# A change to a kernel

A Trainium2 kernel in raw Bass. Each change is traced through the code before it is run; then its result is given, and at the end why.

## The inputs

From the reference program:

~~~python
D_MODEL = 1024
BATCH = 1
SEQ = 512
DEPTH = 1
HEAD_DIM = 64
RWKV_HEADS = D_MODEL // HEAD_DIM
RWKV_WIDTH = RWKV_HEADS * HEAD_DIM
DECAY_LORA = 64
AAA_LORA = 64
GATE_LORA = 160
RWKV_COLS = 3 * RWKV_WIDTH + DECAY_LORA + AAA_LORA + GATE_LORA
GN_EPS = 64e-5
ATTN_PAIRS = ((128, 1), (512, 4), (2048, 16))
ATTN_GROUPS = 3
ATTN_HEADS_PER_GROUP = 4
ATTN_HEADS = ATTN_GROUPS * ATTN_HEADS_PER_GROUP
ATTN_WIDTH = ATTN_HEADS * HEAD_DIM
N_BRANCHES = 2
IN_COLS = RWKV_COLS + 3 * ATTN_WIDTH + N_BRANCHES * D_MODEL
D_FF = 2816
RMS_EPS = 1e-6
NEG_INF = -1e30
DEPTH_2 = 2
CTX_LEN = 256
GRID_W = 64
Q_BLOCK = 128
ROPE_THETA = 10000.0
EPS = 1e-6
MLA_HEADS = 6
MLA_Q_RANK = 256
MLA_KV_RANK = 128
MLA_NOPE = 64
MLA_ROPE = 32
MLA_V = 64
MLA_WIDTH = MLA_HEADS * MLA_V
GQA_HEADS = 6
GQA_KV_HEADS = 2
GQA_HEAD_DIM = 64
GQA_WIDTH = GQA_HEADS * GQA_HEAD_DIM
CONV_CH = 256
CONV_K = 31
MIX_WIDTH = MLA_WIDTH + GQA_WIDTH + CONV_CH
L_MLA_KV = 0
L_MLA_KR = L_MLA_KV + MLA_KV_RANK
def setup_inputs(seed=0):
    out = dict(first_inputs(seed))
    for name, value in second_inputs(seed + 1).items():
        if name != "x":
            out[name + "_2"] = value
    return out
def setup_inputs(seed=0):
    import zlib
    import numpy as np
    out = dict(_drawn_inputs(seed))
    spreads = {}
    factors = {'b_gate': 4.732,
     'rwkv_w2': 8.0,
     'rwkv_a0': 5.392,
     'rwkv_ln_b': 8.0,
     'attn_q_norm': 8.0,
     'attn_k_norm': 8.0,
     'ctx_2': 7.542,
     'c_ctx_2': 2.899,
     'norm_w_2': 8.0,
     'b_mod_2': 6.935,
     'mla_q_norm_2': 8.0,
     'mla_w_uq_2': 3.855,
     'mla_kv_norm_2': 8.0,
     'gqa_q_norm_2': 8.0,
     'gqa_k_norm_2': 8.0,
     'conv_dw_b_2': 8.0,
     'conv_ln_w_2': 8.0,
     'conv_ln_b_2': 8.0,
     'conv_pw_b_2': 8.0}
    for name, (base, spread) in spreads.items():
        noise = np.random.default_rng([zlib.crc32(name.encode()), seed]).standard_normal(out[name].shape)
        drawn = base * np.exp(spread * noise) if base else spread * noise
        out[name] = __import__('jax').numpy.asarray(drawn.astype(out[name].dtype))
    for name, factor in factors.items():
        out[name] = (out[name] * factor).astype(out[name].dtype)
    return out
~~~

## The kernel

This version passes the check below. Parts that the changes do not touch are left out, as marked.

~~~python
from contextlib import ExitStack
import itertools
import numpy as np
import concourse.bass as bass
from concourse import mybir
F32 = mybir.dt.float32
F32R = mybir.dt.float32r
I32 = mybir.dt.int32
ACT = mybir.ActivationFunctionType
ALU = mybir.AluOpType
AX = mybir.AxisListType.X
P = 128
D = 1024
T = 512
TC = 256
TT = T + TC
KT = D // P
# ... lines 18 to 24 left out
RW_HEADS = D // HD
PAIRS = RW_HEADS // 2
W_LORA, A_LORA, G_LORA = 64, 64, 160
RW_COLS = 3 * D + W_LORA + A_LORA + G_LORA
# ... lines 29 to 44 left out
KB = TT // P
MOD_TILES = 3 * D // P
# ... lines 47 to 49 left out
FFN_OUT_LOOPS = KT // 2
LORA_BLOCKS = 3
ROUND_ORDER = "SSSSS" + 12 * "M" + "S"
ATT_BLOCKS = 3 * (AT_TILES - 2)
MERGE_BLOCKS = 4 * KT
OUT_BLOCKS = KT
WIN2 = ["ca0", "cg0", "ca1", "cg1", "mq0", "mq1", "mkv", "kr", "gk", "gv", "gq0", "gq1", "gq2"]
# ... lines 57 to 63 stand in the diff
for step in SMALL2:
    SMALL2_AT[step] = PW0
    PW0 += 2 if step[0] == "q" else 1
SMALL2_BLOCKS = -(-PW0 // UNITS)
PW0 = SMALL2_BLOCKS * UNITS
V0 = PW0 + 4
def columns():
    out, at = {}, 0
# ... lines 72 to 85 left out
COL = columns()
def rope_tables(dim):
    r = dim // 2
    half = r // 2
    freqs = (np.float32(ROPE_THETA) ** (-np.arange(half, dtype=np.float32) / np.float32(half))).astype(np.float32)
    t = np.arange(T)
    cos, sin, partner = np.zeros((dim, T), np.float32), np.zeros((dim, T), np.float32), np.zeros(dim, int)
    for d in range(dim):
        pos = (t // GRID_W if d < r else t % GRID_W).astype(np.float32)
        ang = pos * freqs[d % half]
        first = d % r < half
        cos[d] = np.cos(ang)
        sin[d] = np.sin(ang) * (-1 if first else 1)
        partner[d] = d + half if first else d - half
# ... lines 100 to 108 left out
    before = (s < c).astype(np.float32)
    upto = (s <= c).astype(np.float32)
    after = (s > c).astype(np.float32)
# ... lines 112 to 153 left out
class Steps:
    def __init__(self, counter, names, times=1):
        self.sem, self.base, self.names, self.times, self.next = counter.sem, counter.total, list(names), times, 0
        self.index = {n: k for k, n in enumerate(self.names)}
        assert len(self.index) == len(self.names)
        counter.total += len(self.names) * times
    def at(self, name, i=0):
        return self.sem, self.base + self.index[name] + 1 + i * len(self.names)
    def before(self, name, i):
        assert self.base + self.index[name] + 1 > len(self.names), "a wait below one"
# ... lines 164 to 166 left out
    def inc(self, name):
        assert self.names[self.next % len(self.names)] == name, (self.names[self.next % len(self.names)], name)
        self.next += 1
        return self.sem, 1
class Stage:
    def __init__(self, k, blocks, pe=(), act=(), dve=(), times=1):
        self.k, self.b0, self.times = k, k.blocks, times
        self.entry = {"pe": (k.pe.sem, k.pe.total), "act": (k.act.sem, k.act.total), "dve": (k.dve.sem, k.dve.total)}
        self.pe, self.act, self.dve = Steps(k.pe, pe, times), Steps(k.act, act, times), Steps(k.dve, dve, times)
        k.blocks += blocks * times
    def enter(self, eng, mine):
        for name, (sem, count) in self.entry.items():
            if count:
                eng.wait_ge(sem, count)
        if mine != "pe" and self.b0:
            eng.wait_ge(self.k.blocks_used, self.b0)
def block_kernel(nc, xT, ctxT, vec, square, first, levels, trig, lora, wstream, outT):
    nblocks = wstream.shape[0]
    with ExitStack() as ctx:
# ... lines 186 to 196 left out
        const_in, first_in, levels_in, lora_in, vec_in, ctx_in, trig_in, sin_in, out_done = (
            sem(n) for n in ("const_in", "first_in", "levels_in", "lora_in", "vec_in", "ctx_in", "trig_in", "sin_in", "out_done"))
        tensor_ready, vector_ready = sem("tensor_ready"), sem("vector_ready")
        filled = sem("filled")
        at = [-(-nc.sbuf_base // 64) * 64]
# ... lines 202 to 209 left out
        VEC = fixed("VEC", [P, COL["total"]])
# ... lines 211 to 214 left out
        at[0] = max(at[0], shared_at + 4 * SC["total"])
        TRIG = nc.alloc_sbuf_tensor_at("TRIG", [P, SC["total"]], F32, offset=shared_at)
        EPS, TABLE = fixed("EPS", [P, 2]), fixed("TABLE", [P, 2])
# ... lines 218 to 221 left out
        CROOT = 2 * KB + 2
        ROOTN = fixed("ROOTN", [P, CROOT + 2 * (TC // P)])
        MX2, NM2, DEN2 = (fixed(n, [P, 4 * KB]) for n in ("MX2", "NM2", "DEN2"))
        at[0] = -(-at[0] // 64) * 64
        arena0 = at[0]
        arena = nc.sbuf_usable_end - arena0
        def place(name, shape, offset, dt=F32):
            size = int(np.prod(shape[1:])) * 4
            assert offset + size <= arena, (name, offset + size, arena)
            return nc.alloc_sbuf_tensor_at(name, shape, dt, offset=arena0 + offset)
        class Area:
            def __init__(self, at):
                self.at = at
            def __call__(self, name, shape, dt=F32):
                t = place(name, shape, self.at, dt)
# ... lines 237 to 239 left out
        bank = [psum[i // 2][:, i % 2, :] for i in range(8)]
        two_banks = [psum[i][:, :, :].rearrange("p a n -> p (a n)") for i in range(4)]
        col = lambda name, i=0, rows=slice(0, P): VEC[rows, bass.ds(COL[name] + i, 1)]
        eye, ones, heads = SQC[:, 0:P], SQC[:, P:2 * P], SQC[:, 2 * P:3 * P]
        HALVES = slice(0, UNITS // 2 * P), slice(UNITS // 2 * P, UNITS * P)
        def round_block(act, q, i=0, nb=0):
# ... lines 246 to 248 left out
            for z, half in enumerate(HALVES):
                if q == 0 and z == 1:
                    act.wait_ge(second_in, 16)
                act.activation(WHI[:, q % 2, half], RAW[:, q % 2, half], ACT.Copy).then_inc(rounded, 1)
        def tile_of(t, slot, u, m=P):
            return t[:, slot, u * P:u * P + m]
        def product(pe, out, slot, units, hi, lo, last, ready=None, second=None):
            mm = None
            for n, (u, kt) in enumerate(units):
# ... lines 258 to 274 left out
        class Norm:
            def __init__(self, hf, *groups):
                self.hf, self.groups = hf, groups
                self.blocks = [(g, b) for g, grp in enumerate(groups) for b in range(grp[1] // P)]
                self.order = [(g, t) for t in range(KT) for g in range(len(groups))]
                dve = ["first", "both", "rstd"] + [f"h{g}_{t}" for g, t in self.order[:2]]
                for k_, (g, t) in enumerate(self.order):
                    dve += [f"lo{g}_{t}"] + [f"h{g2}_{t2}" for g2, t2 in self.order[k_ + 2:k_ + 3]]
                self.st = Stage(k, 0, ("early", "sum", "spread"), ["std"] + [f"hi{g}_{t}" for g, t in self.order], dve)
        TOKENS = [(0, b) for b in range(BLOCKS)]
        CTX_TOKENS = [(0, b) for b in range(TC // P)]
        def token_sums(pe, blocks, out, src):
            for m, (g, b) in enumerate(blocks):
# ... lines 288 to 295 left out
        def both_sums(dve, st, w, early, late):
            dve.wait_ge(*st.pe.at("early"))
            dve.tensor_copy(ROOTN[:, 0:w], early[:, 0:w]).then_inc(*st.dve.inc("first"))
            dve.wait_ge(*st.pe.at("sum"))
            dve.wait_ge(*st.dve.at("first"))
            dve.tensor_tensor(ROOTN[:, 0:w], ROOTN[:, 0:w], late[:, 0:w], ALU.add).then_inc(*st.dve.inc("both"))
        def spread_roots(pe, blocks):
            for m, (g, b) in enumerate(blocks):
                mm = pe.matmul(bank[7 - g][:, b * P:(b + 1) * P], ROOTN[:, 2 * m:2 * m + 1].to_broadcast([P, P]), eye, start=True, stop=True)
            return mm
        def token_roots(act, blocks, sums):
            sums = ROOTN if sums is None else sums
            return act.activation(ROOTN[:, 0:2 * len(blocks)], sums[:, 0:2 * len(blocks)], ACT.Sqrt, scale=1.0 / D, bias=EPS[:, 0:1])
        def norm_scalar(act, nm, rounds={}):
# ... lines 310 to 313 left out
            for k_, (g, t) in enumerate(nm.order):
# ... lines 315 to 319 left out
                if shift:
                    ins = act.activation(hi(t), src, ACT.Identity, bias=shift(t))
# ... lines 322 to 324 left out
        def norm_vector(dve, nm, early, late):
# ... lines 326 to 330 left out
            dve.reciprocal(ROOTN[:, 0:w], ROOTN[:, 0:w]).then_inc(*st.dve.inc("rstd"))
# ... lines 332 to 341 left out
            for k_, (g, t) in enumerate(nm.order):
# ... lines 343 to 345 left out
                if shift:
                    ins = dve.scalar_tensor_tensor(out=lo(t), in0=src, scalar=shift(t), in1=high, op0=ALU.add, op1=ALU.subtract)
# ... lines 348 to 352 left out
        def context_sums(pe, out, src):
            return token_sums(pe, CTX_TOKENS, out, src)
        def context_spread(pe, out):
            for m in range(TC // P):
                mm = pe.matmul(out[:, m * P:(m + 1) * P], ROOTN[:, CROOT + 2 * m:CROOT + 2 * m + 1].to_broadcast([P, P]), eye, start=True, stop=True)
            return mm
        def context_hi(act, st, l, hf, ts):
            for t in ts:
                act.wait_ge(*st.dve.at(f"ch{t}"))
                act.activation(H2C[0][:, t, :], hf[:, t % 4, 0:TC], ACT.Identity, bias=MOD[:, l * MOD_TILES + t, 1:2]).then_inc(*st.act.inc(f"chi{t}"))
        def context_lo(dve, st, l, hf, spread):
            dve.wait_ge(*st.pe.at("cspread"))
            def scaled(t):
                if t >= 4:
                    dve.wait_ge(*st.dve.at(f"clo{t - 4}"))
                dve.scalar_tensor_tensor(out=hf[:, t % 4, 0:TC], in0=XC[:, t, :], scalar=MG[:, t, 1:2], in1=spread[:, 0:TC], op0=ALU.mult,
# ... lines 369 to 371 left out
            for t in range(KT):
                dve.wait_ge(*st.act.at(f"chi{t}"))
                dve.scalar_tensor_tensor(out=H2C[1][:, t, :], in0=hf[:, t % 4, 0:TC], scalar=MOD[:, l * MOD_TILES + t, 1:2], in1=H2C[0][:, t, :].bitcast(F32),
                                         op0=ALU.add, op1=ALU.subtract).then_inc(*st.dve.inc(f"clo{t}"))
# ... lines 376 to 379 left out
        def context_his():
            return [f"chi{t}" for t in range(KT)]
        def context_los():
            out = ["ch0", "ch1"]
            for t in range(KT):
                out += [f"clo{t}"] + [f"ch{t + 2}"] * (t + 2 < KT)
            return out
        class FFN:
            def __init__(self, norm_col, updates):
                self.gain, self.updates = norm_col, updates
# ... lines 390 to 395 stand in the diff
                self.squares = SQ_LATE if updates else SQ_FIRST
                self.zero = Stage(k, 0, (), (), ("zero",))
# ... lines 398 to 404 stand in the diff
        XC = place("XC", [P, KT, TC], xc_at)
        fa = Area(0)
        HHI, HLO = fa("HHI", [P, KT, T], F32R), fa("HLO", [P, KT, T], F32R)
        after_h = fa.at
        GHI, GLO = fa("GHI", [P, FT, T], F32R), fa("GLO", [P, FT, T], F32R)
        SILU = fa("SILU", [P, 2, T])
# ... lines 411 to 417 stand in the diff
        NHI, NLO = (place(n, [P, KT, T], (arena - 8 * KT * T) // 32 * 32 + m * 4 * KT * T, F32R) for m, n in enumerate(("NHI", "NLO")))
# ... lines 419 to 425 stand in the diff
        def gained_scalar(act, f, t):
            st = f.pre
            if f.updates:
                act.wait_ge(*st.dve.at(f"x{t}"))
            else:
                act.wait_ge(x_in[t], 16)
            act.activation(HHI[:, t, :], X[:, t, :], ACT.Copy, scale=col(f.gain, t)).then_inc(*st.act.inc(f"hi{t}"))
        def squared_scalar(act, f, t):
            st = f.pre
            if t >= 4:
                act.wait_ge(*st.dve.at(f"add{t - 4}"))
            act.activation(SQ4[:, t % 4, :], X[:, t, :], ACT.Square).then_inc(*st.act.inc(f"sq{t}"))
# ... lines 438 to 442 left out
        def added_vector(dve, f, t):
            st = f.pre
            dve.wait_ge(*st.act.at(f"sq{t}"))
            if t:
                dve.wait_ge(*st.dve.at(f"add{t - 1}"))
                dve.tensor_tensor(bank[6], bank[6], SQ4[:, t % 4, :], ALU.add).then_inc(*st.dve.inc(f"add{t}"))
            else:
                dve.tensor_copy(bank[6], SQ4[:, 0, :]).then_inc(*st.dve.inc("add0"))
        def ffn_tensor(pe, f):
# ... lines 452 to 465 left out
            for q in range(1, 4):
# ... lines 467 to 469 left out
                if q == 1:
                    if not f.updates:
# ... lines 472 to 482 left out
            def down(i):
                q = 0
                for n in range(2):
                    if not (f.updates and isinstance(i, int)):
                        pe.wait_ge(*st.dve.before(f"x{n}", i))
                    for m in range(FFN_OUT_PER_TILE):
                        units = [(u, UNITS * m + u) for u in range(UNITS) if UNITS * m + u < FT]
                        if m == FFN_OUT_PER_TILE - 1:
                            pe.wait_ge(*f.up.dve.last())
                        block_ready(pe, st.b0 + q, i, f.nb)
# ... lines 493 to 499 stand in the diff
                            context_spread(pe, bank[6]).then_inc(*f.context.pe.inc("cspread"))
                        q += 1
            if f.updates:
                down(0)
                with pe.Fori(1, FFN_OUT_LOOPS) as i:
                    down(i)
            else:
                with pe.Fori(0, FFN_OUT_LOOPS) as i:
                    down(i)
        def squares(act, st, parts, n, i, sqt):
            for c, (x, w) in enumerate(parts):
                if not (c and x is XC and "c0" not in st.dve.index):
# ... lines 512 to 514 left out
                act.activation(sqt[c][:, n, :], x[:, i * 2 + n, :], ACT.Square).then_inc(*st.act.inc(f"{'sc'[c]}q{n}"))
        def root_table(act):
            if root_table.loaded:
                act.wait_ge(tabled, root_table.loaded)
            act.activation(TABLE[:, :], EPS[:, 0:2], ACT.Sqrt).then_inc(tabled, 1)
# ... lines 520 to 526 left out
        def sum_squares(dve, st, parts, n, i, squares):
            for c in range(len(parts)):
# ... lines 529 to 533 left out
                dve.tensor_tensor(squares[1][c][:, :], squares[1][c][:, :], squares[0][c][:, 1 - n, :], ALU.add).then_inc(*st.dve.inc(f"{'ab'[c]}{n}"))
        def ffn_scalar(act, f):
# ... lines 536 to 546 left out
            block_out(act, st.b0)
            round_block(act, st.b0 + 2)
            act.wait_ge(*pre.dve.at(f"add{KT - 1}"))
            act.activation(SUMF[:, :], bank[6], ACT.Copy).then_inc(*pre.act.inc("copied"))
            act.activation(ROOTN[:, 2 * KB:CROOT], EPS[:, 0:2], ACT.Sqrt).then_inc(*pre.act.inc("table"))
            act.wait_ge(*pre.pe.at("sum"))
            token_roots(act, TOKENS, bank[5]).then_inc(*pre.act.inc("std"))
# ... lines 554 to 559 stand in the diff
                for n in range(2):
                    act.wait_ge(*st.dve.before(f"mul{n}", i))
                    unit(n, i)
# ... lines 563 to 573 stand in the diff
                round_block(act, st.b0 + 3)
                context_hi(act, C, 0, HFC, range(KT // 2))
                round_block(act, st.b0 + 4)
                context_hi(act, C, 0, HFC, range(KT // 2, KT))
            def step(i):
                for q in range(f.nb):
                    if not (f.updates and isinstance(i, int) and i == 0 and q < 3):
                        round_block(act, st.b0 + q + 2, i, f.nb)
                    if (q + 1) % (f.nb // 2) == 0:
                        n = q // (f.nb // 2)
                        if not f.updates:
                            act.wait_ge(*st.dve.at(f"x{n}", i))
                            act.activation(NHI[:, i * 2 + n, :], X[:, i * 2 + n, :], ACT.Copy, scale=VEC[:, bass.ds(i * 2 + (COL["mix_norm"] + n), 1)])\
# ... lines 587 to 590 left out
            if f.updates:
# ... lines 592 to 594 left out
                step(FFN_OUT_LOOPS - 1)
            else:
                for i in range(FFN_OUT_LOOPS):
                    step(i)
        def ffn_vector(dve, f):
            st, pre = f.up, f.pre
            w = 2 * BLOCKS
# ... lines 602 to 607 stand in the diff
                    block_out(dve, st.b0 + 2 * n, i, 4)
                    dve.tensor_tensor(gate, gate, FRSTD[:, :], ALU.mult).then_inc(*st.dve.inc(f"gate{n}"))
                    block_out(dve, st.b0 + 2 * n + 1, i, 4)
                    dve.tensor_tensor(up, up, FRSTD[:, :], ALU.mult).then_inc(*st.dve.inc(f"up{n}"))
                    dve.wait_ge(*st.act.at(f"silu{n}", i))
                    dve.wait_ge(*st.dve.at(f"up{n}", i))
                    dve.tensor_tensor(up, up, SILU[:, n, :], ALU.mult).then_inc(*st.dve.inc(f"mul{n}"))
                    dve.wait_ge(*st.act.at(f"hi{n}", i))
                    dve.tensor_tensor(GLO[:, i * 2 + n, :], up, GHI[:, i * 2 + n, :].bitcast(F32), ALU.subtract)\
                       .then_inc(*st.dve.inc(f"lo{n}"))
            st = f.down
            f.zero.enter(dve, "dve")
            no_squares(dve, len(f.parts), f.squares).then_inc(*f.zero.dve.inc("zero"))
            dve.wait_ge(*f.zero.dve.at("zero"))
            if f.updates:
# ... lines 623 to 633 stand in the diff
            with dve.Fori(0, FFN_OUT_LOOPS) as i:
                for n in range(2):
                    per = f.nb // 2
                    sum_squares(dve, st, f.parts, n, i, f.squares)
                    block_out(dve, st.b0 + per * (n + 1) - 1, i, f.nb)
                    xt = X[:, i * 2 + n, :]
                    dve.scalar_tensor_tensor(out=xt, in0=bank[4 + n], scalar=0.5, in1=xt, op0=ALU.mult, op1=ALU.add)\
                       .then_inc(*st.dve.inc(f"x{n}"))
                    if not f.updates:
# ... lines 643 to 652 left out
        class PairSet:
            def __init__(self, p, a):
# ... lines 655 to 671 left out
                over = lambda name, at, *shape: place(f"{name}{p}", [P, *shape], at)
# ... lines 673 to 679 left out
                self.BTOK, self.KTOK, self.VTOK = (over(n, e2_at + m * row, CHUNKS, HD) for m, n in enumerate(("BTOK", "KTOK", "VTOK")))
# ... lines 681 to 693 left out
        assert after_pairs <= arena, (after_pairs, arena)
        TWO = range(2)
        STREAMED, MODS, LOOP_BLOCKS = ROUND_ORDER.count("S"), ROUND_ORDER.count("M"), len(ROUND_ORDER)
        S_AT, M_AT = ([n for n, kind in enumerate(ROUND_ORDER) if kind == which] for which in "SM")
        PER_LAYER = MODS // LAYERS
# ... lines 699 to 719 left out
        for p in TWO:
            rw_dve += named(p, "dr", "r", "dv", "v", "csum", "cprev")
# ... lines 722 to 735 left out
        def paired_blocks(pe, b0, parts):
            block_ready(pe, b0)
            block_ready(pe, b0 + 1)
            for t in range(KT):
                for g, (norm, hi, lo, outs) in enumerate(parts):
# ... lines 741 to 745 left out
        def lora_tensor(pe, st):
            D, N = ffn1.down, mix.st
            n_hi, n_lo = (lambda t: NHI[:, t, :]), (lambda t: NLO[:, t, :])
            def gained(tiles):
                for t in tiles:
                    pe.wait_ge(*D.dve.at(f"nl{t % 2}", t // 2))
# ... lines 752 to 755 left out
            early_sums(pe, N, bank[3], D, SQ_FIRST)
            late_sums(pe, N, bank[2], D, SQ_FIRST)
# ... lines 758 to 786 left out
        def lora_vector(dve, st):
# ... lines 788 to 790 left out
            dve.tensor_scalar(KA1[:, :], VEC[:, COL["k_a"]:COL["k_a"] + KT], -1.0, 1.0, ALU.mult, ALU.add).then_inc(*V.inc("ka1"))
# ... lines 792 to 798 left out
            for c in range(LORA_BLOCKS):
# ... lines 800 to 802 left out
                dve.scalar_tensor_tensor(out=LD[:, c, :], in0=LDIF[:, c, :], scalar=col("mu_lora", c), in1=LP[:, c, 1:T + 1], op0=ALU.mult, op1=ALU.add)\
                   .then_inc(*V.inc(f"o{c}"))
        HALF = CHUNKS // 2
        def each_unit(pe, out, lhs, rhs):
            mm = None
            pe.sem_inc(tensor_ready)
            for n in range(CHUNKS):
                for h in range(2):
                    s = slice(h * HD, h * HD + HD)
                    mm = pe.matmul(out(s, n), lhs(s, n), rhs(s, n), start=True, stop=True)
            return mm
        def rwkv_tensor(pe, st):
# ... lines 815 to 822 left out
            with pe.Fori(0, PAIRS // 2) as i:
                def modulation(m):
                    half = m % 2
                    if half == 0:
# ... lines 827 to 831 left out
                    for u in range(KT // 2):
                        kt, cols = half * (KT // 2) + u, slice(u * ROW, (u + 1) * ROW)
# ... lines 834 to 941 left out
                def state_step(n, p):
# ... lines 943 to 946 left out
                    for h in range(2):
                        s = slice(h * HD, h * HD + HD)
                        pe.matmul(o(s), d.BTOK[s, n, :], d.ZS[s, n, HD:2 * HD], start=True, stop=False)
                        mm = pe.matmul(o(s), d.KTOK[s, n, :], d.VTOK[s, n, :], start=False, stop=n == 0)
                    if n:
                        pe.wait_ge(*V.at(f"s{n - 1}_{p}", i))
                        pe.sem_inc(tensor_ready)
                        for h in range(2):
                            s = slice(h * HD, h * HD + HD)
                            mm = pe.matmul(o(s), d.GT[s, n, :], d.SS[s, n, :], start=False, stop=True)
                    mm.then_inc(*S.inc(f"s{n}_{p}"))
                def result(p):
# ... lines 959 to 961 left out
                    for n in range(CHUNKS):
                        for h in range(2):
                            s = slice(h * HD, h * HD + HD)
# ... lines 965 to 1035 left out
        def rwkv_scalar(act, st):
# ... lines 1037 to 1039 left out
            with act.Fori(0, PAIRS // 2) as i:
# ... lines 1041 to 1068 left out
                for p in TWO:
                    d = SETS[p]
                    j = i * 2 + p
                    run("sg", p, d.SG[:, :], d.B[0], ACT.Sigmoid, S.at(f"zw_{p}", i), bias=col("w0", j))
                    run("aa", p, d.AA[:, :], d.B[1], ACT.Sigmoid, S.at(f"za_{p}", i), bias=col("a0", j))
                    run("gg", p, d.GG[:, :], d.B[2], ACT.Copy, S.at(f"g_{p}", i))
                act.dma_start(W3S[:, :, :], lora[:, bass.ds(i * 2 + 2, 2), :]).then_inc(lora_in, 16)
                for p in TWO:
                    d = SETS[p]
                    run("kksq", p, d.E1[:, :], d.RKV[:, 1, :], ACT.Square, V.at(f"k_{p}", i), scale=col("k_k", i * 2 + p))
                def decays(p):
                    d = SETS[p]
                    run("e1", p, d.E1[:, :], d.CSUM[:, :], ACT.Exp, V.at(f"csum_{p}", i), scale=-DECAY)
                    run("e2", p, d.E2[:, :], d.CSUM[:, :], ACT.Exp, scale=DECAY)
                def since_before(p):
                    d = SETS[p]
                    run("e3", p, d.E3[:, :], d.SG[:, :], ACT.Exp, V.at(f"cprev_{p}", i), scale=-DECAY)
# ... lines 1086 to 1092 left out
                for p in TWO:
                    d = SETS[p]
                    run("kkn", p, ROOT[:, p, :], d.B[0][:, 0:2 * BLOCKS], ACT.Sqrt, S.at(f"kkss_{p}", i))
# ... lines 1096 to 1098 left out
                for p in TWO:
                    d = SETS[p]
                    run("am1", p, d.RK[:, :], d.AA[:, :], ACT.Identity, A.at(f"aa_{p}", i), scale=col("k_a", i * 2 + p), bias=KA1[:, bass.ds(i * 2 + p, 1)])
# ... lines 1102 to 1131 left out
                for p in TWO:
                    run("dsq", p, SETS[p].DSQ[:, :], SETS[p].DV[:, :], ACT.Square, V.at(f"dd_{p}", i))
                for p in TWO:
                    run("sd", p, ROOT[:, p, :], SETS[p].B[0][:, 0:2 * BLOCKS], ACT.Sqrt, S.at(f"var_{p}", i), scale=1.0 / HD, bias=EPS[:, 1:2])
                raw(STREAMED - 1)
        def rwkv_vector(dve, st):
# ... lines 1138 to 1144 left out
            with dve.Fori(0, PAIRS // 2) as i:
# ... lines 1146 to 1161 left out
                def shift(c, p):
                    n, out, b = "rkv"[c], SETS[p].RKV[:, c, :], PBUF[p]
                    tt(f"d{n}_{p}", out, b[:, c, 0:T], b[:, c, 1:T + 1], ALU.subtract)
                    stt(f"{n}_{p}", out, out, col("mu_rkv", i * 6 + (p * 3 + c)), b[:, c, 1:T + 1], ALU.mult, ALU.add, V.at(f"d{n}_{p}", i))
# ... lines 1166 to 1206 left out
                for p in TWO:
# ... lines 1208 to 1211 left out
                    dve.tensor_tensor_scan(d.CSUM[:, :], FCC[:, FC["scan"]:FC["scan"] + T], d.SG[:, :], 0.0, ALU.mult, ALU.add)\
# ... lines 1213 to 1233 left out
                for p in TWO:
                    d = SETS[p]
                    tt(f"q_{p}", d.QS[:, :, :], n8(d.B[0]), n8(d.AR[:, 1, :]), ALU.add, S.at(f"q_{p}", i))
                    tt(f"gt_{p}", d.GT[:, :, :], n8(d.B[1]), ident, ALU.add, S.at(f"gt_{p}", i))
# ... lines 1238 to 1243 left out
                for p in TWO:
                    d = SETS[p]
                    stt(f"dd_{p}", d.DV[:, :], d.B[2], -1.0 / HD, d.OS[:, :], ALU.mult, ALU.add, S.at(f"mean_{p}", i))
                for p in TWO:
                    inverse(f"rinv_{p}", ROOT[:, p, :], A.at(f"sd_{p}", i))
                for p in TWO:
# ... lines 1250 to 1252 left out
                    ts(f"n1_{p}", dv, dv, col("ln_w", i * 2 + p), col("ln_b", i * 2 + p), ALU.mult, ALU.add, V.at(f"n0_{p}", i))
                    tt(f"n2_{p}", dv, dv, d.BON[:, :], ALU.add, V.at(f"n1_{p}", i))
# ... lines 1255 to 1257 left out
                for l in range(LAYERS):
                    ms = slice(l * PER_LAYER, (l + 1) * PER_LAYER)
                    bias = VEC[:, bass.ds(COL[f"b_mod{l}"] + i * PER_LAYER, PER_LAYER)].rearrange("p (n o) -> p n o", o=1).to_broadcast([P, PER_LAYER, 2])
                    ins = dve.tensor_tensor(MOD_SUM[:, ms, :], turned[:, ms, 0:2], bias, ALU.add)
                ins.then_inc(*V.inc("mod_sum"))
                dve.wait_ge(*V.at("mod_sum", i))
                for l in range(LAYERS):
                    ms = slice(l * PER_LAYER, (l + 1) * PER_LAYER)
                    ins = dve.tensor_tensor(MOD[:, bass.ds(l * MOD_TILES + i * PER_LAYER, PER_LAYER), :], turned[:, ms, 2:4], MOD_SUM[:, ms, :], ALU.add)
                ins.then_inc(*V.inc("mods"))
        YALO = place("YALO", [P, KT, T], after_h, F32R)
# ... lines 1269 to 1276 left out
        assert att_at.at <= pbuf_at, (att_at.at, pbuf_at)
        att_at.at = after_yh
        YBHI, YBLO = att_at("YBHI", [P, AT_TILES, T], F32R), att_at("YBLO", [P, AT_TILES, T], F32R)
        after_yb = att_at.at
        att_at.at = after_pairs
        SQA, VCH, RNA = (att_at(n, [P, 2, T]) for n in ("SQA", "VCH", "RNA"))
        att_at.at = after_pairs
# ... lines 1284 to 1288 left out
        P1, G1, P0, G0, MF = (place(n, [P, T], gated_at + 4 * T * i) for i, n in enumerate(("P1", "G1", "P0", "G0", "MF")))
        assert gated_at + 4 * 4 * T <= pbuf_at
        early_at = lambda n: PAE[:, n, :] if n < EARLY - 1 else DD[:, 2, :]
        att_at.at = pbuf_at
        UU2, DD2 = att_at("UU2", [P, 3, T]), att_at("DD2", [P, 3, T])
        assert att_at.at <= after_pairs
# ... lines 1295 to 1350 left out
        def attention_in_scalar(act, st):
# ... lines 1352 to 1355 left out
            def square(m):
                if m >= 2:
                    act.wait_ge(*S.at(f"sum{normed(m - 2)}"))
                act.activation(SQA[:, m % 2, :], projected(*NORM_ORDER[m]), ACT.Square).then_inc(*A.inc(f"sq{normed(m)}"))
            def deviation(m):
# ... lines 1361 to 1363 left out
                act.activation(RNA[:, m % 2, :], bank[4 + m % 2], ACT.Sqrt, scale=1.0 / HD, bias=EPS[:, 0:1])\
# ... lines 1365 to 1386 left out
        def attention_in_vector(dve, st):
            A, V, S = st.act, st.dve, st.pe
            st.enter(dve, "dve")
            for m, (c, s) in enumerate(NORM_ORDER):
# ... lines 1391 to 1416 left out
        assert NU == 2 * EARLY
# ... lines 1418 to 1433 left out
        def attention_tensor(pe, st):
# ... lines 1435 to 1442 left out
            def scores(u):
                c, g, h = UNITS_AT[u]
                hs = slice(h * HD, h * HD + HD)
# ... lines 1446 to 1451 left out
            for u, (c, g, h) in enumerate(UNITS_AT):
                hs = slice(h * HD, h * HD + HD)
# ... lines 1454 to 1479 left out
        def attention_scalar(act, st):
            A, V, S = st.act, st.dve, st.pe
            st.enter(act, "act")
            def weights(hp):
                mm = PARTS[hp][1]
                act.wait_ge(*V.at(f"sub{hp}"))
                act.activation(mm, mm, ACT.Exp, scale=HD ** -0.5).then_inc(*A.inc(f"e{hp}"))
# ... lines 1487 to 1494 left out
            def filler_out(b):
                block_out(act, st.b0 + b)
                if b % 2 == 0:
                    n = b // 2 if b < 2 * EARLY else MERGE_ORDER[0]
                    act.wait_ge(*V.at(f"pa{b // 2 - 1}")) if b else None
                    act.activation(G0[:, :], bank[6 if b == 0 else 7 if b < 2 * EARLY else 0], ACT.Sigmoid, bias=col("b_gate", n)).then_inc(*A.inc(f"ga{n}"))
            filler_round(0)
            filler_out(0)
            for u, (c, g, h) in enumerate(UNITS_AT):
                hs = slice(h * HD, h * HD + HD)
# ... lines 1505 to 1507 left out
                for b in range(BLOCKS):
                    cols = slice((2 * b + (2 - width(g) if b else 1)) * P, (2 * b + 2) * P)
                    ins = act.activation(PEX[:, cols], two_banks[u % 2][:, cols], ACT.Exp, scale=HD ** -0.5, bias=NM[:, u, b:b + 1],
# ... lines 1511 to 1538 left out
        def attention_vector(dve, st):
# ... lines 1540 to 1544 left out
            def den_out(u):
                c, g, h = UNITS_AT[u]
                hs = slice(h * HD, h * HD + HD)
                dve.wait_ge(*S.at(f"db{u}"))
                dve.tensor_copy(in_order(PARTS[c % 2][2][hs, g, :], g), ordered(two_banks[2][hs, 0:T], g)).then_inc(*V.inc(f"d{u}"))
            def combine(hp, part):
# ... lines 1551 to 1561 left out
                elif part == 1:
# ... lines 1563 to 1565 left out
                    tt("s0", RS[:, 0, :], dd[:, 0, :], dd[:, 1, :], ALU.add)
                    after("s0")
                    tt("s1", RS[:, 1, :], RS[:, 0, :], dd[:, 2, :], ALU.add)
# ... lines 1569 to 1581 left out
            for u, (c, g, h) in enumerate(UNITS_AT):
                sc = two_banks[u % 2]
                dve.wait_ge(*S.at(f"sc{u}"))
                if g == 0:
                    dve.tensor_tensor(sc[:, P:2 * P], sc[:, P:2 * P], mask(1, 1), ALU.add)
                    dve.tensor_tensor(four(sc)[:, 1:, :], four(sc)[:, 1:, :], mask(0, 2).rearrange("p (o n) -> p o n", o=1)
                                      .to_broadcast([P, BLOCKS - 1, 2 * P]), ALU.add).then_inc(*V.inc(f"mk{u}"))
                else:
                    dve.tensor_tensor(four(sc)[:, :, P:], four(sc)[:, :, P:], mask(g, 1).rearrange("p (o n) -> p o n", o=1)
                                      .to_broadcast([P, BLOCKS, P]), ALU.add).then_inc(*V.inc(f"mk{u}"))
# ... lines 1592 to 1613 left out
        assert ma.at == gated_at
        SIN = place("SIN", [P, T], xc_at - 4 * T)
        assert max(gated_at + 5 * 4 * T, upper) <= xc_at - 4 * T
# ... lines 1617 to 1621 left out
        for b, (q, n) in enumerate(merge_blocks()):
# ... lines 1623 to 1626 left out
        def merge_tensor(pe, st):
            A, V = st.act, st.dve
            before = {6: att.act.at(f"u{NU - 1}"), 7: att.dve.at(f"pa{EARLY - 1}")}
            for b, (q, n) in enumerate(merge_blocks()):
# ... lines 1631 to 1639 left out
        def merge_scalar(act, st):
            A, V = st.act, st.dve
            before = {"ga": "pa7"}
            for b, (q, n) in enumerate(merge_blocks()):
# ... lines 1644 to 1647 left out
                if b and q[0] == "g":
# ... lines 1649 to 1652 left out
                    act.activation(G0[:, :] if q == "ga" else second_gate(n), bank[merge_bank(q, n)], ACT.Sigmoid,
                                   bias=col("b_gate", n + (KT if q == "gb" else 0))).then_inc(*A.inc(f"{q}{n}"))
# ... lines 1655 to 1658 left out
            act.dma_start(XC[:, :, :], ctxT).then_inc(ctx_in, 16)
            act.dma_start(TRIG[:, :], trig[:, 0:SC["total"]]).then_inc(trig_in, 16)
            act.dma_start(SIN[:, :], trig[:, SC["total"]:]).then_inc(sin_in, 16)
        def merge_vector(dve, st):
            A, V = st.act, st.dve
            st.enter(dve, "dve")
            for b, (q, n) in enumerate(merge_blocks()):
# ... lines 1666 to 1675 left out
                dve.tensor_tensor(MF[:, :], early_at(n) if n < EARLY else P0[:, :], P1[:, :], ALU.add).then_inc(*V.inc(f"sum{n}"))
# ... lines 1677 to 1696 left out
        def out_vector(dve, f):
            st = f.pre
            st.enter(dve, "dve")
            for t in range(KT):
                block_out(dve, st.b0 + t)
                dve.tensor_tensor(X[:, t, :], bank[4 + t % 2], X[:, t, :], ALU.add).then_inc(*st.dve.inc(f"x{t}"))
                gained_vector(dve, f, t)
                added_vector(dve, f, t)
        class Layer:
            def __init__(self, l):
                self.l, self.last = l, l == LAYERS - 1
                self.width = T if self.last else TT
                self.parts = [(0, T)] if self.last else [(0, T), (T, TC)]
# ... lines 1710 to 1815 left out
        sa.at = after_h2c
# ... lines 1817 to 1860 left out
        def win_tensor(pe, L, before):
            st, C, N = L.win, L.context, L.norm.st
# ... lines 1863 to 1868 left out
            if not L.last:
                pe.wait_ge(*C.dve.at(f"clo{KT - 1}"))
# ... lines 1871 to 1878 left out
            if L.last:
# ... lines 1880 to 1882 left out
                context_sums(pe, bank[4][:, 2 * KB:], [SQ_LATE[0][1][:, 1, :]]).then_inc(*S.inc("csum"))
# ... lines 1884 to 1889 left out
            if L.last:
                pe.wait_ge(*V.at("crstd"))
                context_spread(pe, bank[5]).then_inc(*S.inc("cspread"))
            for t in range(FRONT2):
                if t >= 2:
# ... lines 1895 to 1899 left out
                    for at, n, out in L.parts_of(t):
                        if at:
                            pe.wait_ge(*C.dve.at(f"clo{KT - 1}"))
# ... lines 1903 to 1935 left out
                if t == VAR_AFTER:
                    pe.wait_ge(*A.at("csq"))
                    conv_sum(pe, L, SQ2, 6, False).then_inc(*S.inc("var"))
        RW_LAST = {0: "cg0", 1: "cg0", 2: "cg1", 3: "cg1", 4: "lo mq", 5: "lo mq", 6: "lo mkv", 7: "kr ctx", 8: "rope gk"}
        def win_scalar(act, L):
# ... lines 1941 to 1944 left out
            if L.last:
                act.wait_ge(*V.at("cboth"))
                act.activation(ROOTN[:, CROOT:], ROOTN[:, CROOT:], ACT.Sqrt, scale=1.0 / D, bias=EPS[:, 0:1]).then_inc(*A.inc("cstd"))
            for t in range(FRONT2):
# ... lines 1949 to 1997 left out
                if t == MEAN_AFTER:
# ... lines 1999 to 2001 left out
                    ins.then_inc(*A.inc("csq"))
# ... lines 2003 to 2007 left out
        def win_vector(dve, L):
# ... lines 2009 to 2016 left out
            if L.last:
                w = 2 * (TC // P)
                dve.wait_ge(*S.at("csum"))
                dve.tensor_copy(ROOTN[:, CROOT:], bank[4][:, 0:w]).then_inc(*V.inc("cfirst"))
                dve.wait_ge(*V.at("cfirst"))
                dve.tensor_tensor(ROOTN[:, CROOT:], ROOTN[:, CROOT:], bank[4][:, 2 * KB:2 * KB + w], ALU.add).then_inc(*V.inc("cboth"))
                dve.wait_ge(*A.at("cstd"))
                dve.reciprocal(ROOTN[:, CROOT:], ROOTN[:, CROOT:]).then_inc(*V.inc("crstd"))
# ... lines 2025 to 2041 left out
            for t in range(FRONT2):
                tile = WIN2[t] if t < len(WIN2) else None
                for s in L.win_plan().get(t, ()):
# ... lines 2045 to 2067 left out
                    else:
# ... lines 2069 to 2075 left out
                        dve.tensor_tensor(dst, dst, rn[:, 0:T], ALU.add).then_inc(*V.inc(f"rope {name}"))
                if tile == "kr":
# ... lines 2078 to 2083 left out
                    dve.tensor_tensor(KR[up, 0:T], KR[up, 0:T], RW[up, t % 4, 0:T], ALU.add).then_inc(*V.inc("kr rope"))
# ... lines 2085 to 2149 left out
        def small_scalar(act, L):
# ... lines 2151 to 2163 left out
            for i in range(2):
                for at, n, place_at in cp:
                    ins = act.activation(RW[:, i, at:at + n], CACC[:, i, place_at:place_at + n], ACT.Silu,
                                         scale=col(f"cln_w{l}", i), bias=col(f"cln_b{l}", i))
# ... lines 2168 to 2338 left out
        def heads_vector(dve, L):
# ... lines 2340 to 2356 left out
            def inverse(j):
                c, h = 2 * j % COLS, COLS + 2 * j % COLS
                dve.wait_ge(*A.at(f"exh{2 * j + 1}"))
                if us[2 * j][3] < BLOCKS:
                    dve.tensor_tensor(DEN2[:, c:c + 2], DEN2[:, c:c + 2], DEN2[:, h:h + 2], ALU.add).then_inc(*V.inc(f"dn{j}"))
# ... lines 2362 to 2434 left out
        def out2_vector(dve, L):
            st = L.out
            st.enter(dve, "dve")
            with dve.Fori(0, KT // 2) as i:
                for n in range(2):
                    sum_squares(dve, st, L.sources, n, i, SQ_LATE)
                    block_out(dve, st.b0 + n, i, 2)
                    for c, (at, w) in enumerate(L.parts):
                        x = (XC if c else X)[:, i * 2 + n, :]
                        dve.scalar_tensor_tensor(out=x, in0=bank[4 + n + 2 * c][:, 0:w],
                                                 scalar=MOD[:, i * 2 + (L.l * MOD_TILES + 2 * KT + n), c:c + 1], in1=x,
                                                 op0=ALU.mult, op1=ALU.add).then_inc(*st.dve.inc(f"{'xc'[c]}{n}"))
# ... lines 2447 to 2459 left out
        def final_vector(dve, st):
# ... lines 2461 to 2463 left out
            dve.reciprocal(ROOTN[:, 0:2 * BLOCKS], ROOTN[:, 0:2 * BLOCKS]).then_inc(*st.dve.inc("rstd"))
# ... lines 2465 to 2485 left out
        def _(sp):
            sp.dma_start(VEC[:, :], vec).then_inc(vec_in, 16)
            sp.dma_start(X[:, 0, :], xT[:, 0, :]).then_inc(x_in[0], 16)
            for half, landed in zip(HALVES, (raw_full[0], second_in)):
                sp.dma_start(RAW[:, 0, half], wstream[0][:, half]).then_inc(landed, 16)
# ... lines 2491 to 2506 left out
        def _(pool):
            pool.memset(EPS[:, 0:1], RMS_EPS).then_inc(filled, 1)
            pool.memset(EPS[:, 1:2], GN_EPS).then_inc(filled, 1)
            for s in range(2):
                for z, half in enumerate(HALVES):
                    pool.wait_ge(rounded, 2 * s + z + 1)
                    pool.tensor_tensor(WLO[:, s, half], RAW[:, s, half], WHI[:, s, half].bitcast(F32), ALU.subtract).then_inc(split, 1)
            with pool.Fori(1, nblocks // 2) as i:
                for s in range(2):
                    for z, half in enumerate(HALVES):
                        pool.wait_ge(rounded, i * 4 + (2 * s + z + 1))
                        pool.tensor_tensor(WLO[:, s, half], RAW[:, s, half], WHI[:, s, half].bitcast(F32), ALU.subtract).then_inc(split, 1)
# ... lines 2519 to 2537 left out
        def _(act):
# ... lines 2539 to 2561 left out
            act.wait_ge(ctx_in, 16)
# ... lines 2563 to 2570 left out
        def _(dve):
# ... lines 2572 to 2589 left out
            dve.wait_ge(ctx_in, 16)
# ... lines 2591 to 2751 left out
~~~

## The check

Each version is built for the chip and then run in the instruction-level simulator with its race detector on. The run must end, and the outputs must be finite and agree with the reference within bounds. A version can fail by a data race, a semaphore race, a deadlock, NaN or inf, wrong values, a read of memory that it has not written, or a refusal by the build. The simulator fills memory that was never written with NaN and refuses most reads of bytes that still belong to an earlier tile. The race detector takes semaphore waits and drains, with what follows from them, as order. Queue order serves between TensorE's matmuls and transposes, except in the row-tile case below; on another engine it does not order a compute instruction's write after an earlier compute instruction's read, whatever the distance. It also counts as data races, when nothing orders them, two engines on one PSUM bank and 32-partition quadrant, reads included; two matmuls from different row tiles of one tiling mode into one bank and quadrant; and two Pool instructions in which different Q7 cores both read or both write the same 16 partitions, the cores being counted from each operand's start partition. A wait on an engine's compute instruction covers its earlier compute instructions. Most reads of SBUF or PSUM bytes last written under another tensor's name are refused, padding included.

## Change 1, to the kernel above

~~~diff
--- before.py
+++ after.py
@@ -57,7 +57,7 @@
 GATE2_BLOCKS = Y_TILES
 FRONT2 = len(WIN2) + GATE2_BLOCKS
 TAPS_AFTER = {2: (0, 7), 3: (0, 8), 4: (0, 8), 5: (0, 8), 13: (1, 6), 14: (1, 6), 15: (1, 6), 16: (1, 6), 17: (1, 7)}
-MEAN_AFTER, VAR_AFTER = 18, 19
+MEAN_AFTER, VAR_AFTER = 19, 20
 CONTEXT_AFTER = {1: range(0, KT // 2), 2: range(KT // 2, KT)}
 SMALL2 = [(kind, int(h)) for kind, h in (s.split() for s in "q 0,kn 0,q 1,kn 1,q 2,q 3,kn 2,q 4,q 5".split(","))]
 SMALL2_AT, PW0 = {}, 0
@@ -390,6 +390,8 @@
                 names = lambda *kinds: [f"{n}{t}" for t in range(KT) for n in kinds]
                 self.pre = Stage(k, KT if updates else 0, ("sum", "spread"), (names("hi", "sq") if updates else names("hi") + names("sq")) + ["copied", "table", "std", "rstd"],
                                  (names("x", "lo", "add") if updates else names("lo") + names("add")) + ["root"])
+                if updates:
+                    self.squared = Stage(k, 0, (), ("csq0", "csq1"), ("ca0", "ca1", "ca2"))
                 self.up = Stage(k, 4, (), ("silu0", "hi0", "silu1", "hi1"), ("gate0", "up0", "mul0", "lo0", "gate1", "up1", "mul1", "lo1"), FT // 2)
                 self.nb = 2 * FFN_OUT_PER_TILE
                 self.parts = [(X, T)]
@@ -398,7 +400,7 @@
                 nexts = () if updates else ("nh",)
                 if updates:
                     self.mod_gain = Stage(k, 0, (), (), ("gain",))
-                    self.context = Stage(k, 0, ("csum", "cspread"), ["csq0", "csq1", "cstd"] + context_his(), ["ca0", "ca1", "ca2", "crstd"] + context_los())
+                    self.context = Stage(k, 0, ("csum", "cspread"), ["cstd"] + context_his(), ["crstd"] + context_los())
                 self.down = Stage(k, self.nb, (), [f"{n}{z}" for z in range(2) for n in nexts + ("sq", "cq")[:len(self.parts)]],
                                   [f"{n}{z}" for z in range(2) for n in ("a", "b")[:len(self.parts)] + ("x",) + ("nl",) * (not updates)], FFN_OUT_LOOPS)
         xc_at = (arena - 4 * KT * TC) // 64 * 64
@@ -411,7 +413,8 @@
         SUMF, FRSTD = fa("SUMF", [P, T]), fa("FRSTD", [P, T])
         upper = fa.at
         SQ_LATE = ([fa("SQX", [P, 2, T]), fa("SQCTX", [P, 2, TC])], [fa("SUMX", [P, T]), fa("SUMCTX", [P, TC])])
-        assert fa.at <= xc_at
+        sums_end = fa.at
+        assert sums_end + 4 * KT * TC <= xc_at
         fb = Area(0)
         SQ_FIRST = ([fb("SQX1", [P, 2, T])], [fb("SUMX1", [P, T])])
         assert fb.at <= after_h
@@ -419,7 +422,8 @@
         ca = Area(0)
         H2C = [ca(n, [P, KT, TC], F32R) for n in ("H2CHI", "H2CLO")]
         after_h2c = ca.at
-        CSQ, HFC = ca("CSQ", [P, KT, TC]), ca("HFC", [P, 4, TC])
+        HFC = ca("HFC", [P, 4, TC])
+        CSQ = place("CSQ", [P, KT, TC], sums_end)
         assert ca.at <= after_h
         na = Area(after_h)
         SQ4, HF = na("SQ4", [P, 4, T]), na("HF", [P, 4, T])
@@ -493,7 +497,7 @@
                         product(pe, bank[4 + n], (st.b0 + q) % 2, units, lambda t: GHI[:, t, :], lambda t: GLO[:, t, :],
                                 (m == 0, m == FFN_OUT_PER_TILE - 1)).then_inc(k.blocks_used, 1)
                         if f.updates and isinstance(i, int) and q == 0:
-                            pe.wait_ge(*f.context.dve.at("ca2"))
+                            pe.wait_ge(*f.squared.dve.at("ca2"))
                             context_sums(pe, bank[3], [CSQ[:, 0, :]]).then_inc(*f.context.pe.inc("csum"))
                         if f.updates and isinstance(i, int) and q == 1:
                             pe.wait_ge(*f.context.dve.at("crstd"))
@@ -554,6 +558,11 @@
             round_block(act, st.b0 + 3)
             act.wait_ge(*pre.pe.at("spread"))
             act.activation(FRSTD[:, :], bank[7], ACT.Copy).then_inc(*pre.act.inc("rstd"))
+            if f.updates:
+                act.wait_ge(ctx_in, 16)
+                for z in range(2):
+                    half = slice(z * KT // 2, (z + 1) * KT // 2)
+                    act.activation(CSQ[:, half, :], XC[:, half, :], ACT.Square).then_inc(*f.squared.act.inc(f"csq{z}"))
             unit(0, 0, head=True)
             unit(1, 0)
             with act.Fori(1, FT // 2) as i:
@@ -563,11 +572,7 @@
             st = f.down
             if f.updates:
                 C = f.context
-                act.wait_ge(ctx_in, 16)
                 C.enter(act, "act")
-                for z in range(2):
-                    half = slice(z * KT // 2, (z + 1) * KT // 2)
-                    act.activation(CSQ[:, half, :], XC[:, half, :], ACT.Square).then_inc(*C.act.inc(f"csq{z}"))
                 round_block(act, st.b0 + 2)
                 act.wait_ge(*C.pe.at("csum"))
                 act.activation(ROOTN[:, CROOT:], bank[3][:, 0:2 * (TC // P)], ACT.Sqrt, scale=1.0 / D, bias=EPS[:, 0:1]).then_inc(*C.act.inc("cstd"))
@@ -602,6 +607,13 @@
             dve.wait_ge(*pre.act.at("std"))
             dve.reciprocal(ROOTN[:, 0:w], ROOTN[:, 0:w]).then_inc(*pre.dve.inc("root"))
             dve.wait_ge(*pre.act.at("rstd"))
+            if f.updates:
+                C = f.squared
+                dve.wait_ge(*C.act.at("csq1"))
+                for z, n in enumerate((KT // 2, KT // 4, KT // 8)):
+                    if z:
+                        dve.wait_ge(*C.dve.at(f"ca{z - 1}"))
+                    dve.tensor_tensor(CSQ[:, 0:n, :], CSQ[:, 0:n, :], CSQ[:, n:2 * n, :], ALU.add).then_inc(*C.dve.inc(f"ca{z}"))
             with dve.Fori(0, FT // 2) as i:
                 for n in range(2):
                     gate, up = bank[2 * n], bank[2 * n + 1]
@@ -623,11 +635,6 @@
                 C = f.context
                 gain_vector(dve, 0, f.mod_gain)
                 C.enter(dve, "dve")
-                dve.wait_ge(*C.act.at("csq1"))
-                for z, n in enumerate((KT // 2, KT // 4, KT // 8)):
-                    if z:
-                        dve.wait_ge(*C.dve.at(f"ca{z - 1}"))
-                    dve.tensor_tensor(CSQ[:, 0:n, :], CSQ[:, 0:n, :], CSQ[:, n:2 * n, :], ALU.add).then_inc(*C.dve.inc(f"ca{z}"))
                 dve.wait_ge(*C.act.at("cstd"))
                 dve.reciprocal(ROOTN[:, CROOT:], ROOTN[:, CROOT:]).then_inc(*C.dve.inc("crstd"))
                 context_lo(dve, C, 0, HFC, bank[6])
~~~

### Trace

1. The hunks in order.
   - `MEAN_AFTER, VAR_AFTER` go from 18, 19 to 19, 20 (the win stage's convolution sums).
   - A new `Stage` named `squared` (act `csq0`, `csq1`; dve `ca0` to `ca2`) stands between `pre` and `up`, and those names leave `context`.
   - `sums_end` is named, and the assert grows by 4*KT*TC = 8192 bytes.
   - `HFC` moves to directly after `H2C`, and `CSQ` moves from the H area to `sums_end`.
   - PE's wait before `context_sums` into bank[3] becomes `f.squared.dve.at("ca2")`.
   - Act's squares and its `ctx_in` wait move before `unit(0, 0, head=True)`.
   - DVE's three folds move before the up loop.
   - The old copies are removed on act and on DVE.

2. Constants. MIX_WIDTH is 384 + 384 + 256 = 1024. If `Y_TILES` is MIX_WIDTH / P = 8, `FRONT2` is 13 + 8 = 21, so t runs from 0 to 20. Then `if t == VAR_AFTER` still fires at t = 20, the last trip. The plan lines that consume these constants are left out; nothing printed makes 19 and 20 illegal.

3. Counter order. Does `squared` sit in execution order on each engine? Act issues `rstd` of `pre`, then `csq0`, `csq1`, then the silu steps. DVE issues `root`, `ca0` to `ca2`, then `gate0`. Both match the creation order pre, squared, up. The entry of `up` now contains csq1 and ca2, but no printed line enters `up`; it could not have been entered ahead of its head before either, since its entry already held `rstd`, which needs PE's `spread`. The entries of `zero`, `mod_gain` and `context` come later and are reached in the same order. The assert in `inc` holds on the printed lines.

4. Space. HHI/HLO take 32768 bytes, GHI/GLO 2*22*512*4 = 90112 (FT = 2816/128 = 22), SILU 4096, SUMF and FRSTD 4096, so `upper` is 131072. SQ_LATE adds 4096 + 2048 + 2048 + 1024 = 9216, giving `sums_end` = 140288, and CSQ ends at 148480. The assert needs an arena of at least 156672. `SIN` at `xc_at - 4 * T` stays clear of CSQ only from 158720. The arena size depends on left-out allocations and the total cannot be formed.

5. Bytes under the new names. CSQ's eight rows are written in two halves of four by act under the name CSQ before `ca0` reads them, and `ca0` waits for `csq1`. XC is covered by `act.wait_ge(ctx_in, 16)` directly before. Earlier users of CSQ's bytes on PE and DVE precede `pre`'s `spread` and `add7`, both already waited for by act. HFC occupies bytes 16384 to 20480, inside the H area, and is written by DVE only after `C.enter(dve, "dve")`, whose entry holds the whole up stage and the zero step. Its later reuse by `sa` falls in stages that enter afterwards.

6. DVE folds. Trip 0 adds rows 4:8 into 0:4, trip 1 rows 2:4 into 0:2, trip 2 row 1 into row 0. Trips 1 and 2 wait for the preceding fold, which the Trainium skill's VectorE page requires for a read after a write on that engine. All operands are SBUF F32 starting at partition 0. Act's copies write SBUF. The operands are legal.

7. Can the earlier position deadlock? Act's csq steps need only the DMA that act itself issued in `merge_scalar`. DVE's folds need csq1. Neither needs PE work beyond `spread`, which act has passed already. No cycle appears here.

8. What went with the moved waits. The old `ca2` was issued after `C.enter(dve, "dve")` and after the whole up loop on DVE, so PE's wait on it also covered every DVE access of the up stage. The new `ca2` is issued before `dve.Fori(0, FT // 2)`. The question is what else protects bank[3].

9. Who uses bank[3]. In the up loop, `gate, up = bank[2 * n], bank[2 * n + 1]`; for n = 1, `up` is bank[3]. Last trip i = 10: DVE runs `up1` and `mul1` in place on bank[3], then waits for `hi1`, then `lo1` reads `up` into GLO tile 21. PE's new access is `context_sums(pe, bank[3], ...)` in `down(0)`, at n = 0, m = 0, q = 0.

10. PE's waits on the way to that matmul:
   - `before(f"x{n}", i)` is skipped, because `f.updates` holds and i is the integer 0.
   - `pe.wait_ge(*f.up.dve.last())` runs only for `m == FFN_OUT_PER_TILE - 1`. Act rounds `st.b0 + 2`, `+ 3` and `+ 4` around the context work, and each up trip takes four blocks of KT units, so UNITS is 8 and FFN_OUT_PER_TILE is 3. That wait is at q = 2, after csum.
   - `block_ready(pe, st.b0 + 0, ...)` concerns the weight block.
   - The product reads G tiles 0 to 7 and writes bank[4].
   - Then comes the `ca2` wait, satisfied since before the up loop.

11. Could block readiness bring in the order indirectly? Pool splits block `st.b0` after act rounds it. Act first enters `context` and then rounds `st.b0 + 2`, so blocks `st.b0` and `st.b0 + 1` are rounded earlier, within the up units. The body of `unit` is left out, but act's `hi1` precedes DVE's `lo1`, and act's first printed wait that covers the final `lo1` is `C.enter(act, "act")`. Nothing printed before block `st.b0` covers it. The `blocks_used` counts come from PE and here say nothing about DVE having finished with bank[3] in the last trip.

12. Consequence. The csum matmuls write bank[3] while the last `mul1` or `lo1` may still access it. The first product of `down(0)` stands between them in time, but it is work on PE's own queue and orders nothing with DVE. The PSUM page of the Trainium skill treats a TensorE write and a VectorE access to one bank and quadrant at once as a collision, whatever the columns. The detector takes waits and drains as order, and no printed wait joins the pair.

13. Remaining places. `crstd` is waited for after csum, so it cannot help. Act's `cstd` reads bank[3] after `csum` and after `C.enter`, so it is ordered. bank[6] for `cspread` comes after `crstd`, which follows DVE's `C.enter`. These are clean.

14. Ranking. The uncovered pair on bank[3], csum against the last trip's `mul1`/`lo1`, is present on every run as far as the printed lines go, and the detector needs no bad timing to report it. The SIN overlap and the space assert are only possible, depending on hidden sizes. The forecast is a data race on PSUM bank 3 at the start of the second FFN's down stage.

Verdict before the run: it fails with a data race (chance of passing: 9 in 100).

### Result

The version failed with a data race.

~~~text
PsumBankConflict: PSUM bank conflict (core 0): PE WRITE(psum1) and the earlier DVE WRITE(psum1) both use PSUM bank 3, partitions 0-31, and nothing orders them: the earlier instruction is DVE instruction #845 and engine PE is only synchronized with DVE instructions through #841.
Prior Instruction I-14284 : DVE TensorTensor wait:S[vector_steps]>=R[DVE_tmp_14281] out=[dt.float32@psum1_set+512:[[1024, 128], [1, 512]]] in=[dt.float32@psum1_set+512:[[1024, 128], [1, 512]], dt.float32@SILU_73_set+512:[[1024, 128], [1, 512]]] op=AluOpType.mult  update:S[vector_steps]++1
Current Instruction I-4535 :  PE Matmult wait:S[vector_steps]>=736 out=[dt.float32@psum1_set+512:[[1024, 128], [1, 2]]] in=[dt.float32@SQC_54_set+128:[[384, 128], [1, 2]], dt.float32@CSQ_87_set:[[2048, 128], [1, 128]]] start_tensor_calc=True stop_tensor_calc=True tile_size=(128, 128) tile_position=(0, 0) 
~~~

## Trying a fix

Step 12 found it. The prior TensorTensor, DVE #845, is `mul1` on bank[3]; the Matmult waiting for `vector_steps` 736 is csum behind `ca2`, and PE knows DVE only through #841. PE must wait for `f.up.dve.last()`, which also covers `ca2`; the folds stay early.

~~~diff
--- before.py
+++ after.py
@@ -498,5 +498,5 @@
                                 (m == 0, m == FFN_OUT_PER_TILE - 1)).then_inc(k.blocks_used, 1)
                         if f.updates and isinstance(i, int) and q == 0:
-                            pe.wait_ge(*f.squared.dve.at("ca2"))
+                            pe.wait_ge(*f.up.dve.last())
                             context_sums(pe, bank[3], [CSQ[:, 0, :]]).then_inc(*f.context.pe.inc("csum"))
                         if f.updates and isinstance(i, int) and q == 1:
~~~

The last `lo1` follows `mul1` and `ca2` on the same counter, so one wait orders csum after both bank users and the folded row. `lo1` needs only act's `hi1` and finished up products, so no cycle is expected, and no count changes. What remains is what the early stop could hide: `CSQ` overlapping `SIN` if the arena is below 158720 bytes, or the win stage's sums at 19 and 20 meeting left-out lines. Passing is more likely than not. Chance of passing: 77 in 100.

The patched version passed the check.

The run confirms that waiting for `f.up.dve.last()` removes the bank[3] race and that no further fault shows under the check; the patched version was not run on a chip. This cures the fault: `lo1` is the last user of bank[3], so no order beyond the needed one is added for that bank. It gives up overlap of csum and the q = 1 product with that `lo1`. The early folds stay.

## Why change 1 failed

The deciding rule, that two engines may not stand unordered on one bank and quadrant, comes from the check. Before the change, `ca2` was issued behind `C.enter(dve, "dve")`, after the up loop, so PE's wait on it also covered `mul1` and `lo1` by position.

The PSUM page of the Trainium skill says that a real overlap raises `PSUM_COLLISION` and corrupts data. Whether a chip would overlap here was not run: the first product of `down(0)` runs in between and may hide it.

The trace in hindsight. The forecast before the first run was right, for the right cause. Steps 8 to 10 and 12 decided it, and they hold.

Recounted: `CSQ` ends at 140288 + 8192 = 148480, the assert needs 156672, `SIN` is clear from 158720, and the last trip is i = 10.

Step 11 rested on the left-out body of `unit`; the message settles it, since PE reached only #841. Steps 2, 4 and 5 rested on left-out plans, sizes and earlier uses. The patched version keeps the `CSQ` placement and the later `MEAN_AFTER` and `VAR_AFTER`, so the space assert and the possible `SIN` overlap that step 14 names did no harm under this check.

To carry over. When a producer is moved ahead of other work on its engine, list what a wait on it used to cover by its position there, PSUM banks included. Each of those accesses that conflicts with something the consumer does after the wait, be it a read or a write, must be ordered before it in some other way.
